# A change to a kernel

A Trainium2 kernel in raw Bass. Each change is traced through the code before it is run; then its result is given, and at the end why.

## The inputs

From the reference program:

~~~python
D_MODEL = 1024
BATCH = 1
SEQ = 1024
DEPTH = 1
CHUNK = 64
Q_BLOCK = 128
HEAD_DIM = 64
N_HEADS_FOX = 8
N_HEADS_DSA = 8
IDX_HEADS = 8
IDX_DIM = 64
TOPK_MAX = 256
ROPE_THETA = 10000.0
N_GROUPS = 4
EXPERTS_PER_GROUP = 8
N_EXPERTS = N_GROUPS * EXPERTS_PER_GROUP
TOP_K_INNER = 2
D_EXPERT = 512
EPS = 1e-6
W_FOX = N_HEADS_FOX * HEAD_DIM
W_DSA = N_HEADS_DSA * HEAD_DIM
IN_SPLITS = (W_FOX, W_FOX, W_FOX, N_HEADS_FOX,
             W_DSA, HEAD_DIM, HEAD_DIM,
             IDX_HEADS * IDX_DIM, IDX_DIM, IDX_HEADS,
             D_MODEL, D_MODEL)
IN_COLS = 3 * W_FOX + N_HEADS_FOX + W_DSA + 2 * HEAD_DIM + IDX_HEADS * IDX_DIM + IDX_DIM + IDX_HEADS + 2 * D_MODEL
N_ATTN_HEADS = 8
N_DELTA_HEADS = 8
ATTN_WIDTH = N_ATTN_HEADS * HEAD_DIM
DELTA_WIDTH = N_DELTA_HEADS * HEAD_DIM
MIX_WIDTH = ATTN_WIDTH + DELTA_WIDTH
DILATED_BRANCHES = ((128, 1), (512, 4), (2048, 16))
PAD_UNIT = 2048
N_BUCKETS = 32
MAX_DISTANCE = 2048
CONV_WIDTH = 4
NEG_INF = -1e30
def setup_inputs(seed=0):
    out = dict(first_inputs(seed))
    for name, value in second_inputs(seed + 1).items():
        if name != "x":
            out[name + "_2"] = value
    return out
def setup_inputs(seed=0):
    import zlib
    import numpy as np
    out = dict(_drawn_inputs(seed))
    spreads = {}
    factors = {'ada_b': 2.975,
     'norm1_g': 5.06,
     'norm2_g': 2.759,
     'b_gate': 8.0,
     'qn_fox': 8.0,
     'kn_fox': 8.0,
     'qn_dsa': 8.0,
     'kn_dsa': 8.0,
     'router_b_grp': 8.0,
     'router_b_exp': 8.0,
     'norm_attn_g_2': 4.325,
     'rel_bias_2': 3.257,
     'delta_norm_g_2': 8.0,
     'norm_ffn_g_2': 3.701}
    for name, (base, spread) in spreads.items():
        noise = np.random.default_rng([zlib.crc32(name.encode()), seed]).standard_normal(out[name].shape)
        drawn = base * np.exp(spread * noise) if base else spread * noise
        out[name] = __import__('jax').numpy.asarray(drawn.astype(out[name].dtype))
    for name, factor in factors.items():
        out[name] = (out[name] * factor).astype(out[name].dtype)
    return out
~~~

## The kernel

This version passes the check below. Parts that the changes do not touch are left out, as marked.

~~~python
from contextlib import ExitStack, contextmanager
import numpy as np
import concourse.bass as bass
from concourse import mybir
P = 128
S = 1024
D = 1024
NT = S // P
KD = D // P
H = 8
DH = 64
W = H * DH
# ... lines 13 to 35 left out
AX = mybir.AxisListType.X
# ... lines 37 to 53 left out
def stage(nc, g):
# ... lines 55 to 57 left out
    while numbers:
        run = sum(1 for n, number in enumerate(numbers) if number == numbers[0] + n)
# ... lines 60 to 77 left out
        last = nc.tensor.matmul(out[:, j:j + 1], row[:, j * P:(j + 1) * P], pick[:, :], start=True, stop=True)
# ... lines 79 to 90 left out
def modulation(nc, g, x_dram, space, aT, o):
    NJ = 6 * D // P
    with stage(nc, g) as ctx:
# ... lines 94 to 96 left out
        row = [aT[:, 2 + b, 0:CH] for b in range(2)]
# ... lines 98 to 116 left out
        for n, v in enumerate([g.d["c"][0], g.d["c_2"][0], g.d["norm1_g"][0], g.d["norm2_g"][0],
# ... lines 118 to 239 left out
def sparse_columns(nc, g, x_dram, o, hT, dqT, dkT, iqT, ikT, dv, wi, scratch, space, aT):
    G = H + 1
    HF = DH // 2
    REST = 3 * DH + 2 * H
    with stage(nc, g) as ctx:
        sb = lambda n, shape, dt=F32: ctx.enter_context(nc.sbuf_tensor("sc_" + n, shape, dt))
        bank = [ctx.enter_context(nc.psum_tensor(f"sc_bank{b}", [P, CH], F32)) for b in range(8)]
# ... lines 247 to 249 left out
        X, Y = ([scratch[:, n * 2 * G * DH:(n + 1) * 2 * G * DH].rearrange("p (s h d) -> p s h d", s=2, d=DH) for n in (b, b + 1)] for b in (0, 2))
# ... lines 251 to 278 left out
        def _(pe):
# ... lines 280 to 293 left out
            def flip_y(t):
                pe.wait_ge(ready, t + 1)
                for n, (s, to) in enumerate(turns):
# ... lines 297 to 300 left out
                    if to is None:
                        for j in range(2):
                            for half in (slice(0, DH), slice(DH, P)):
                                last = nc.tensor.matmul(ps[half, j, :], Y[t % 2][:, j, H, :], g.ident[:, :], start=True, stop=True)
                    else:
                        for j in range(H // 2):
                            last = nc.tensor.transpose(ps[:, j, :], Y[t % 2][:, s, 2 * j:2 * j + 2, :].rearrange("p h d -> p (h d)"), g.ident[:, :])
# ... lines 308 to 320 left out
        def _(act):
# ... lines 322 to 336 left out
            def copy_y(t):
                cols = slice(t * P, (t + 1) * P)
                for n, (s, to) in enumerate(turns):
# ... lines 340 to 348 left out
            for t in range(NT):
# ... lines 350 to 352 left out
                nc.scalar.copy(X[t % 2][:, 0, H, :], bank[4][:, 0:DH])
                nc.scalar.copy(dv[:, t, :], bank[4][:, DH:2 * DH])
                nc.scalar.copy(X[t % 2][:, 1, H, :], bank[4][:, 2 * DH:3 * DH])
                nc.scalar.copy(wi[:, t, :], bank[4][:, 3 * DH:REST]).then_inc(rest_copied, 1)
                act.wait_ge(dq_done, t + 1)
                nc.scalar.copy(X[t % 2][:, 0, 0:H, :], bank[2][:, :].rearrange("p (h d) -> p h d", d=DH)).then_inc(dq_copied, 1)
# ... lines 359 to 365 left out
                nc.scalar.copy(X[t % 2][:, 1, 0:H, :], bank[3][:, :].rearrange("p (h d) -> p h d", d=DH)).then_inc(iq_copied, 1)
# ... lines 367 to 370 left out
        def _(dve):
# ... lines 372 to 379 left out
            def rotate(t, s):
                a, b = X[t % 2][:, s, :, 0:HF], X[t % 2][:, s, :, HF:DH]
                to = Y[t % 2][:, s, :, :]
# ... lines 383 to 390 left out
            for t in range(NT):
                mine = X[t % 2][:, 0, :, :]
# ... lines 393 to 418 left out
    columns = [C_FQ, C_FK, C_FV] + list(range(C_GATE, N1, CH))
# ... lines 420 to 443 left out
def choose(nc, g, iqT, ikT, mask, hT, wi, space, aT):
    HALF = [slice(0, DH), slice(DH, P)]
    with stage(nc, g) as ctx:
# ... lines 447 to 455 left out
        row = [sb(f"row{b}", [P, CH]) for b in range(2)]
        one = sb("one", [P, 1])
# ... lines 458 to 467 left out
        columns, vectors, tasks, shares, left = side_work()
# ... lines 469 to 472 left out
        gates = [i for i, (n, t) in enumerate(tasks) if columns[n] >= C_GATE]
# ... lines 474 to 476 left out
        def _(sp):
            sp.dma_start(gate_bias[:, :], row_bcast(g.d["b_gate"][0], 2 * D)).then_inc(bias_loaded, 16)
            for i, (n, t) in enumerate(tasks):
# ... lines 480 to 490 left out
        def _(pe):
# ... lines 492 to 511 left out
            for u, (t, p) in enumerate(pairs):
# ... lines 513 to 515 left out
                for c in range(0, w_, CH):
                    n = min(CH, w_ - c)
                    for a in range(2):
                        last = nc.tensor.matmul(s_ps[a][:, c // CH, 0:n], iqT[HALF[a], p, t * P:(t + 1) * P], ikT[HALF[a], c:c + n], start=True, stop=True)
# ... lines 520 to 523 left out
        def _(act):
# ... lines 525 to 533 left out
            for u, (t, p) in enumerate(pairs):
# ... lines 535 to 616 left out
def attending(nc, g, dqT, dkT, dv, wi, mask, space, dsa, aT):
    PAIRS = H // 2
    HALF = [slice(0, DH), slice(DH, P)]
    with stage(nc, g) as ctx:
        sb = lambda n, shape, dt=F32: ctx.enter_context(nc.sbuf_tensor("ad_" + n, shape, dt))
        qk = space[:, 0:NT * 2 * W].rearrange("p (t n) -> p t n", n=2 * W)
        qkT = qk.rearrange("p t (s h n) -> p t s h n", s=2, n=P)
        by_head = lambda a: a.rearrange("p (h d) -> p h d", d=DH)
# ... lines 625 to 630 left out
        lf, tmp, before = (space[:, 13 * D + 3 * P + n * NT * H:13 * D + 3 * P + (n + 1) * NT * H].rearrange("p (t h) -> p t h", h=H) for n in range(3))
        F = space[:, 14 * D - NT * H:14 * D].rearrange("p (h t) -> p h t", t=NT)
# ... lines 633 to 663 left out
        groups, sums, lines, turn_group, share_group, n = [], None, None, {}, [], 0
        for u, (fox, t, ps) in enumerate(units):
# ... lines 666 to 688 left out
        smalls += [(gcol[half, s:s + 1], g.d[name][0].rearrange("(d u) -> d u", u=1)) for s, name in enumerate(("qn_fox", "kn_fox")) for half in HALF]
        block = ctx.enter_context(nc.Block())
        @block.sync
        def _(sp):
# ... lines 693 to 698 left out
            sp.dma_start(qk, rows(g.d["proj1"])[:, :, C_FQ:C_FQ + 2 * W]).then_inc(qk_loaded, 16)
# ... lines 700 to 722 left out
        def _(pool):
            pool.wait_ge(qk_loaded, 16)
            for t in range(NT):
                if t >= 2:
                    pool.wait_ge(q_reduced, t - 1)
                nc.gpsimd.tensor_tensor(square[t % 2], qk[:, t, :], qk[:, t, :], ALU.mult).then_inc(squared, 1)
            pool.wait_ge(q_inverted, 1)
            for t in range(NT):
                nc.gpsimd.tensor_tensor(by_head(qk[:, t, :]), by_head(qk[:, t, :]), q_stat[:, t, :].unsqueeze(2).broadcast_to([P, 2 * H, DH]), ALU.mult).then_inc(normed, 1)
# ... lines 732 to 743 left out
        def _(pe):
# ... lines 745 to 747 left out
            def scores(u):
# ... lines 749 to 755 left out
                for i, p in enumerate(ps):
                    for c in range(0, w, CH):
                        n = min(CH, w - c)
                        for a in range(2):
                            q = qkT[HALF[a], t, 0, p, :] if fox else dqT[HALF[a], p, t * P:(t + 1) * P]
                            k = qkT[HALF[a], c // P:(c + n) // P, 1, p, :] if fox else dkT[HALF[a], c:c + n]
# ... lines 762 to 765 left out
            def flips(u, n, first, blocks):
                pe.wait_ge(exped, 2 * pairs_before[u] + blocks[-1][0] + 1)
                room(n)
                for b, (i, j) in enumerate(blocks):
# ... lines 770 to 778 left out
            def values(u):
# ... lines 780 to 787 left out
                for n, p in enumerate(ps):
                    for j in range(t + 1):
                        for a in range(2):
                            h = 2 * p + a
                            to = v[:, j, h * DH:(h + 1) * DH] if fox else dv[:, j, :]
                            last = nc.tensor.matmul(o_ps[T % 2][HALF[a], p, :], to, eT[u % 2][:, (2 * n + a) * (t + 1) + j, :], start=j == 0, stop=j == t)
# ... lines 794 to 813 left out
            for u in range(U):
                if u + 1 < U:
                    scores(u + 1)
                for i, group in enumerate(groups[u]):
# ... lines 818 to 883 left out
        def _(dve):
# ... lines 885 to 916 left out
            for u in range(U):
# ... lines 918 to 947 left out
                if U_REDUCE <= u < U_REDUCE + NT:
                    t = u - U_REDUCE
                    dve.wait_ge(squared, t + 1)
                    nc.vector.tensor_reduce(q_stat[:, t, :], by_head(square[t % 2]), AX, ALU.add).then_inc(q_reduced, 1)
# ... lines 952 to 983 left out
NG, EG, NE, F = 4, 8, 32, 512
# ... lines 985 to 991 left out
HALF = P // 2
# ... lines 993 to 997 left out
def joining(nc, g, space, dsa, aT):
# ... lines 999 to 1001 left out
    with stage(nc, g) as ctx:
        sb = lambda n, shape, dt=F32: ctx.enter_context(nc.sbuf_tensor("jn_" + n, shape, dt))
        duo = [ctx.enter_context(nc.psum_tensor(f"jn_duo{b}", [P, 2, CH], F32)) for b in range(4)]
        bank = [duo[b // 2][:, b % 2, :] for b in range(8)]
# ... lines 1006 to 1021 left out
        both = sb("both", [P, NT, 2, NE])
# ... lines 1023 to 1034 left out
        CHUNKS, Q = 6 * D // CH, 32
        acc, acc_turned = sb("acc", [P, CH]), sb("acc_turned", [P, CH])
        parts, same_row = sb("parts", [P, CHUNKS, CH // Q]), sb("same_row", [P, Q])
# ... lines 1038 to 1121 left out
        def _(pe):
# ... lines 1123 to 1221 left out
            for q in range(P // Q):
                some = parts[:, :, :].rearrange("p n (j q) -> p (n j) q", q=P // Q)[:, :, q]
                last = nc.tensor.matmul(bank[4][q * Q:(q + 1) * Q, 0:CHUNKS * CH // P], same_row[:, :], some, start=True, stop=True)
            last.then_inc(summed, 1)
            bias_lines(1)
            for n, columns in enumerate((range(2 * EARLY), range(2 * EARLY, 2 * NT))):
# ... lines 1228 to 1342 left out
        def _(dve):
# ... lines 1344 to 1349 left out
            V.tensor_reduce(same_row[:, :], g.ident[:, :].rearrange("p (a i) -> p i a", i=Q), AX, ALU.add).then_inc(rows_same, 1)
# ... lines 1351 to 1376 left out
            def weigh(at, t, ks=range(KD)):
                if (at, t) in chunk_at:
# ... lines 1379 to 1393 left out
                    V.tensor_reduce(parts[:, n, :], acc_turned[:, :].rearrange("p (b i) -> p b i", i=Q), AX, ALU.add).then_inc(folded, 1)
# ... lines 1395 to 1446 left out
            chain(V.memset(ahead[:, 0, NE // 2:NE], HALF / P))
# ... lines 1448 to 1490 left out
            chain(TS(taken_off[:, :], size_rank[:, :], NE // 4 - 0.5, float(HALF), ALU.is_lt, ALU.mult))
# ... lines 1492 to 1549 left out
def experts(nc, g, ctx, space, dsa, aT, duo, affine, affine_loaded, merged, tiles):
# ... lines 1551 to 1559 left out
    act_s, act_t = (dsa[:, 7 * D + n * F:7 * D + (n + 1) * F] for n in range(2))
# ... lines 1561 to 1589 left out
        last = turns_but(sp, 1)
        more = turns_but(sp, 2)
# ... lines 1592 to 1653 left out
        turn(last, final=True)
# ... lines 1655 to 1668 left out
        def gather(at, n, b, where=2):
# ... lines 1670 to 1691 left out
    def tensor(pe):
        last_turn = turns_but(pe, 1)
        pe.sem_inc(y_done, 1)
        def up(places, ps, done):
            wide = P // len(places)
            for k in range(KD):
                for n, place in enumerate(places):
# ... lines 1699 to 1709 left out
        def down(places):
            wide = P // len(places)
            for c in range(0, D, CH):
                for k in range(F // P):
                    for n, place in enumerate(places):
# ... lines 1715 to 1763 left out
        for n, (r, h) in enumerate(lines):
# ... lines 1765 to 1767 left out
    def scalar(act):
# ... lines 1769 to 1777 left out
        with act.Fori(0, turns) as i:
            for b in range(3):
                act.wait_ge(a_done, i * 3 + (b + 1))
                act.wait_ge(acted, i * 3 + b)
                nc.scalar.activation(act_s[:, :], a_ps[:, :], ACT.Silu).then_inc(silu, 1)
# ... lines 1783 to 1794 left out
    def vector(dve):
# ... lines 1796 to 1804 left out
        def activate(n):
            dve.wait_ge(silu, n + 1)
            dve.wait_ge(b_done, n + 1)
            nc.vector.tensor_tensor(act_t[:, :], act_s[:, :], b_ps[:, :], ALU.mult).then_inc(acted, 1)
# ... lines 1809 to 1842 left out
    def did(self, instruction):
        instruction.then_inc(self.sem, 1)
    def wait(self, eng, name, t):
        if t >= 0:
            eng.wait_ge(self.sem, len(self.names) * t + self.names.index(name) + 1)
LEVELS = 5
# ... lines 1849 to 1852 left out
D_START, D_PACE = 53.0, 70.0
LOCAL_AT, LOCAL_STEP = 36.0, 2.25
# ... lines 1855 to 1864 left out
def mixer(nc, g, space):
# ... lines 1866 to 1868 left out
    with stage(nc, g) as ctx:
        sb = lambda n, shape: ctx.enter_context(nc.sbuf_tensor("mx_" + n, shape, F32))
        duo = [ctx.enter_context(nc.psum_tensor(f"mx_duo{b}", [P, 2, CH], F32)) for b in range(4)]
        bank = [duo[b // 2][:, b % 2, :] for b in range(8)]
        by_head = lambda b: b[:, :].rearrange("p (h d) -> p h d", d=DH)
# ... lines 1874 to 1901 left out
        qg, vb, kb, dw, diag, dec = (as_heads(early, n) for n in range(2, 8))
        decT, T_, vnew, o = (as_heads(late, n) for n in range(4))
        M, MT = [as_heads(late, 4 + b) for b in range(2)], [as_heads(late, 6 + b) for b in range(2)]
        qgT, wT = [sb(f"qgT{b}", pairs) for b in range(2)], [sb(f"wT{b}", pairs) for b in range(2)]
        kd, u, qk = ([sb(f"{n}{b}", heads) for b in range(2)] for n in ("kd", "u", "qk"))
        z, ssq = sb("z", heads), sb("ssq", heads)
        state = sb("state", [P, H // 2, DH])
# ... lines 1909 to 1934 left out
        pe_l = Steps(sem("pe_l"), ["kT", "qT", "qgT", "decay", "kk", "qk", "MT"] + [n for l in range(LEVELS) for n in (f"M{l}", f"MT{l}", f"up{l}")
                                  if n not in ("up0", f"MT{LEVELS - 1}")] + [f"up{LEVELS}", "u", "w", "wT"])
        act_l = Steps(sem("act_l"), ["kT", "qgT", "exp", "MT"] + rounds + ["u"])
        dve_l = Steps(sem("dve_l"), ["rhs", "diag", "qT", "sub", "M", "qk", "T"] + [n for l in range(LEVELS) for n in (f"MT{l}", f"up{l}")
                                    if n not in ("up0", f"MT{LEVELS - 1}")] + [f"up{LEVELS}", "w", "wT"])
        pool_l = Steps(sem("pool_l"), ["qg", "kd", "decT"])
        pe_s = Steps(sem("pe_s"), [n + j for j in "01" for n in ("wS", "qS", "kv", "qkv")])
        dve_s = Steps(sem("dve_s"), ["vnew0", "state0", "vnew1", "state1", "squares", "y"])
        act_s = Steps(sem("act_s"), ["o", "root"])
# ... lines 1944 to 1950 left out
        HALF = [slice(0, DH), slice(DH, P)]
# ... lines 1952 to 1958 left out
        at = B_START
# ... lines 1960 to 1971 left out
        kept = [n for n, j in enumerate(jobs) if j[1] in ("qkv", "z", "v")]
        piece = {"qkv": KD, "z": KD // 2, "v": KD // 2, "q": KD // 4, "k": KD // 4}
        place_of = {j[1:]: kept.index(n) for n, j in enumerate(jobs) if n in kept}
        done_by = lambda kind, columns=range(4): max(n for n, j in enumerate(jobs) if j[1] == kind and j[3] in columns) + 1
# ... lines 1976 to 1987 left out
        for unit, (t, ps) in enumerate(order):
# ... lines 1989 to 2003 left out
        local_at = lambda t, n: D_START + D_PACE * t + LOCAL_AT + LOCAL_STEP * n
# ... lines 2005 to 2009 left out
        for a in HALF:
# ... lines 2011 to 2014 left out
        def _(sp):
# ... lines 2016 to 2023 left out
            def halves():
                cols = [C_Z, C_Z + 256, C_VA, C_VA + 256, C_QA, C_QA + 256, C_KA, C_KA + 256]
                for n, c in enumerate(cols):
# ... lines 2027 to 2033 left out
                    else:
                        need = max(i for i, j in enumerate(jobs) if j[1] == "q" and j[3] // 2 == n % 2) + 1
# ... lines 2036 to 2038 left out
            def stores():
                for n, i in enumerate(kept):
# ... lines 2041 to 2105 left out
        def _(pe):
            mm = lambda out, a, b, start=True, stop=True: nc.tensor.matmul(out, a, b, start=start, stop=stop)
            C, X, Y, Z, S_, Q = (by_head(bank[b]) for b in range(2, 8))
# ... lines 2109 to 2121 left out
            def project():
                for n, (at, kind, t, c) in enumerate(jobs):
# ... lines 2124 to 2152 left out
            def table_sums():
# ... lines 2154 to 2158 left out
                for n, sel in enumerate((last_sel[:, 0, :], last_sel[:, 1, :], own[:, :])):
                    last = nc.tensor.matmul(bank[4][:, NT * H * n:NT * H * (n + 1)], sel, flat(tab[:, 0, :, :]), start=True, stop=True)
                last.then_inc(lasts, 1)
            def local():
                for t in range(NT):
                    k_, q_ = (qkv[:, a:a + W] for a in (W, 0))
                    yield local_at(t, 0)
# ... lines 2166 to 2171 left out
                    pe_l.did(last)
# ... lines 2173 to 2175 left out
                    pe_l.did(last)
                    yield local_at(t, 1)
                    pool_l.wait(pe, "qg", t)
                    dve_l.wait(pe, "wT", t - 1)
                    for n in range(4):
                        last = nc.tensor.transpose(Zp[:, n, :], qg[:, 2 * n:2 * n + 2, :].rearrange("p h d -> p (h d)"), g.ident[:, :])
                    pe_l.did(last)
                    yield local_at(t, 2)
                    dve_l.wait(pe, "diag", t)
                    act_l.wait(pe, "kT", t)
                    pe_l.did(mm(flat(X), square_ones[:, :], flat(diag[:, :, :])))
                    yield local_at(t, 3)
                    dve_l.wait(pe, "qT", t)
                    act_l.wait(pe, "qgT", t)
                    for par in range(2):
                        other = 1 - par
                        for hh in range(4):
                            for a in HALF:
                                kk = mm(Y[a, 2 * hh + par, :], dkT[HALF[par], hh, a], dkT[HALF[par], hh, a])
                                kq = mm(Z[a, 2 * hh + other, :], dkT[HALF[other], hh, a], dqT[HALF[other], hh, a])
                        if par == 0:
                            kk.then_inc(kk_even, 1)
                            kq.then_inc(kk_even, 1)
                            pe.wait_ge(kk_even, 2 * (t + 1))
                    pe_l.did(kk)
                    pe_l.did(kq)
                    yield local_at(t, 7)
                    dve_l.wait(pe, "M", t)
                    for h in range(H):
                        for a in HALF:
                            last = mm(X[a, h, :], M[0][a, h, :], g.ident[a, a])
                    pe_l.did(last)
                    for l in range(LEVELS):
                        a_, b_ = M[l % 2], MT[l % 2]
                        yield local_at(t, 9 + 3 * l)
                        if l == 0:
                            act_l.wait(pe, "MT", t)
                        else:
                            act_l.wait(pe, f"M{l - 1}", t)
                            dve_l.wait(pe, f"MT{l - 1}", t)
                        if l == 0:
                            for h in range(H):
                                for a in HALF:
                                    last = mm(X[a, h, :], b_[a, h, :], a_[a, h, :])
                            pe_l.did(last)
                            yield local_at(t, 10)
                            for h in range(H):
                                for a in HALF:
                                    last = mm(Y[a, h, :], a_[a, h, :], b_[a, h, :])
                            pe_l.did(last)
                        elif l < LEVELS - 1:
                            for phase in range(2):
                                for n in range(4):
                                    for r in range(2):
                                        h, to = n + 4 * phase, r ^ phase
                                        xx = mm(X[HALF[to], h, :], b_[HALF[r], h, :], a_[HALF[r], h, :])
                                        h, to = n + 4 * (1 - phase), r ^ (1 - phase)
                                        yy = mm(Y[HALF[to], h, :], a_[HALF[r], h, :], b_[HALF[r], h, :])
                                if phase == 0:
                                    xx.then_inc(first_crossed, 1)
                                    yy.then_inc(first_crossed, 1)
                                    pe.wait_ge(first_crossed, 2 * ((LEVELS - 2) * t + l))
                            pe_l.did(xx)
                            pe_l.did(yy)
                        else:
                            for n in range(4):
                                for r in range(2):
                                    mm(X[HALF[r], n, :], b_[HALF[r], n, :], a_[HALF[r], n, :])
                                    last = mm(Y[HALF[1 - r], n + 4, :], b_[HALF[r], n + 4, :], a_[HALF[r], n + 4, :])
                            pe_l.did(last)
                        if l >= 1:
                            yield local_at(t, 11 + 3 * l)
                            dve_l.wait(pe, f"up{l - 1}" if l > 1 else "T", t)
                            if l == 1:
                                dve_l.wait(pe, "qk", t)
                            for n in range(4):
                                for r in range(2):
                                    mm(Z[HALF[r], n, :], a_[HALF[r], n, :], T_[HALF[r], n, :])
                                    mm(C[HALF[1 - r], n + 4, :], a_[HALF[r], n + 4, :], T_[HALF[r], n + 4, :], stop=False)
                                for r in range(2):
                                    last = mm(C[HALF[1 - r], n + 4, :], g.ident[HALF[r], HALF[r]], T_[HALF[r], n + 4, :], start=False)
                            pe_l.did(last)
                    yield local_at(t, 25)
                    act_l.wait(pe, f"M{LEVELS - 1}", t)
                    dve_l.wait(pe, f"up{LEVELS - 1}", t)
                    for h in range(H):
                        for a in HALF:
                            last = mm(Z[a, h, :], M[LEVELS % 2][a, h, :], T_[a, h, :])
                    pe_l.did(last)
# ... lines 2265 to 2278 stand in the diff
                        last = nc.tensor.transpose(Zp[:, n, :], dw[:, 2 * n:2 * n + 2, :].rearrange("p h d -> p (h d)"), g.ident[:, :])
                    pe_l.did(last)
            def scan():
                kvp = bank[6][:, 0:256].rearrange("p (h d) -> p h d", d=DH)
                for t in range(NT):
                    for j, a in enumerate(HALF):
                        yield scan_at(t, 5 * j)
                        if j == 0:
                            dve_l.wait(pe, "wT", t)
# ... lines 2288 to 2300 stand in the diff
                                pe.wait_ge(state_even, 2 * (2 * t + j + 1))
                        pe_s.did(ws)
                        pe_s.did(qs)
                        yield scan_at(t, 5 * j + 2)
                        dve_s.wait(pe, f"vnew{j}", t)
                        pool_l.wait(pe, "kd", t)
                        for hh in range(4):
                            for par in range(2):
                                last = mm(kvp[HALF[par], hh, :], kd[t % 2][a, 2 * hh + par, :], vnew[a, 2 * hh + par, :])
                        pe_s.did(last)
# ... lines 2311 to 2317 stand in the diff
                    pe.wait_ge(e_copied[n % 2], n // 2)
            def scores(u):
                t, ps = order[u]
                w_ = (t + 1) * P
                if u == 0:
                    pe.wait_ge(copied, len(jobs))
                    dve_l.wait(pe, "wT", NT - 1)
                    act_l.wait(pe, "u", NT - 1)
                else:
                    pe.wait_ge(reduced, 2 * pairs_before[u])
                for i, p in enumerate(ps):
                    for c in range(0, w_, CH):
                        n = min(CH, w_ - c)
                        for a in range(2):
                            last = mm(s_ps[a][:, i + c // CH, 0:n], qT[HALF[a], p, t * P:(t + 1) * P], kT[HALF[a], p, c:c + n])
                            if c + n == w_:
                                last.then_inc(scored[a], 1)
            def flips(u, n, first, blocks):
                pe.wait_ge(exped, 2 * pairs_before[u] + blocks[-1][0] + 1)
                room(n)
                for b, (i, j) in enumerate(blocks):
                    last = nc.tensor.transpose(t_ps[n % 2][:, b, :], part_of(u, i)[:, j * P:(j + 1) * P], g.ident[:, :])
                last.then_inc(flipped, 1)
            def shares(T):
                n = share_group[T]
                pe.wait_ge(inverted, T + 1)
                room(n)
                for p in range(PAIRS):
                    last = nc.tensor.transpose(t_ps[n % 2][:, p, :], share[T % 2][:, p, :], g.ident[:, :])
                last.then_inc(flipped, 1)
            def values(u):
                t, ps = order[u]
                T = row_tile[u]
                pe.wait_ge(e_copied[0], (group_end[u] + 1) // 2)
                pe.wait_ge(e_copied[1], group_end[u] // 2)
                if u == 0:
                    pe.wait_ge(v_loaded[0], 16)
                    pe.wait_ge(v_loaded[1], 16)
                    act_s.wait(pe, "o", NT - 1)
                    dve_s.wait(pe, "state1", NT - 1)
                if opens(u) and T >= 2:
                    pe.wait_ge(taken, T - 1)
                for n, p in enumerate(ps):
                    for j in range(t + 1):
                        for a in range(2):
                            h = 2 * p + a
                            last = mm(o_ps[T % 2][HALF[a], p, :], v[:, j, h * DH:(h + 1) * DH], eT[u % 2][:, (2 * n + a) * (t + 1) + j, :], start=j == 0, stop=j == t)
                last.then_inc(weighted, 1)
            def dense():
                yield scan_at(NT - 1, 0.5)
                scores(0)
                yield scan_at(NT - 1, 5.5)
                scores(1)
            weave(norm(), project(), table_sums(), local(), scan(), dense())
            for unit in range(U):
                if 1 <= unit < U - 1:
                    scores(unit + 1)
                for i, group in enumerate(groups[unit]):
                    flips(unit, *group)
                    if i == min(1, len(groups[unit]) - 1) and unit >= 1:
                        values(unit - 1)
                if unit - 1 in ends:
                    shares(ends.index(unit - 1))
            shares(NT - 1)
            values(U - 1)
        def copy_group(eng, u, i, copy_):
            n, first, blocks = groups[u][i]
            eng.wait_ge(flipped, n + 1)
            if u >= 2:
                eng.wait_ge(weighted, u - 1)
            copy_(eT[u % 2][:, first:first + len(blocks), :], t_ps[n % 2][:, 0:len(blocks), :]).then_inc(e_copied[n % 2], 1)
        @block.scalar
        def _(act):
            def norm():
                chain = g.chain(act)
                for t in range(NT + 1):
                    if t < NT:
                        yield N3_PACE * (t - 1) + 1.0
                        act.wait_ge(n_loaded[t], 16)
                        if t >= 2:
# ... lines 2398 to 2406 left out
                            last = nc.scalar.activation(hT[:, k, (t - 1) * P:t * P], by_pair(bank[2])[:, k, :], ACT.Identity,
                                                        bias=shift[:, k:k + 1], scale=ngain[:, k:k + 1])
                        last.then_inc(n_low, 1)
            def project():
                chain = g.chain(act)
                for n, (at, kind, t, c) in enumerate(jobs):
                    yield at + (3.6 if kind in "zv" else 7.0) + 3.5 * B_STRETCH * (KD // piece[kind] - 1) / 2 * (at >= B_START)
                    act.wait_ge(product, n + 1)
                    ps = bank[n % 2]
                    if kind == "z" and c == 0:
                        nc.scalar.copy(ab[:, t, :], ps[:, 256:ZB])
                    if kind in ("q", "k"):
                        to = qT if kind == "q" else kT
                        nc.scalar.mul(to[:, c, t * CH:(t + 1) * CH], ps[:, :], DH ** -0.5 if kind == "q" else 1.0).then_inc(copied, 1)
                    else:
                        i = kept.index(n)
                        if i >= 4:
                            act.wait_ge(stored[i % 4], 16 * (i // 4))
                        wide_ = CH if kind == "qkv" else 256
                        nc.scalar.copy(out[i % 4][:, 0:wide_], ps[:, 0:wide_]).then_inc(copied, 1)
            def tables():
                chain = g.chain(act)
                yield A_START + 8.0
                act.wait_ge(small, 16 * len(smalls))
                act.wait_ge(to_act, 1)
                chain(nc.scalar.activation(t1[:, :, :], tz[:, :, :], ACT.Abs))
                chain(nc.scalar.activation(t1[:, :, :], t1[:, :, :], ACT.Exp, scale=-1.0))
                nc.scalar.activation(alog[:, :], alog[:, :], ACT.Exp)
                chain(nc.scalar.activation(t1[:, :, :], t1[:, :, :], ACT.Ln, bias=1.0))
                nc.scalar.activation(tab[:, 1, :, :], ab[:, :, 0:H], ACT.Sigmoid).then_inc(from_act, 1)
                yield A_START + 14.0
                act.wait_ge(to_act, 2)
                for n in (2, 3, 5, 6):
                    last = nc.scalar.activation(tab[:, n, :, :], tab[:, n, :, :], ACT.Exp)
                last.then_inc(from_act, 1)
            def conv():
                for t in range(NT):
                    for c in range(3):
                        yield prep_at(t) + 10.0 * c + 5.0
                        act.wait_ge(convolved, 3 * t + c + 1)
                        part_ = qkv[:, c * CH:(c + 1) * CH]
                        nc.scalar.activation(part_, part_, ACT.Silu).then_inc(silued, 1)
                    yield prep_at(t) + 29.0
                    act.wait_ge(p_summed, 2 * t + 2)
                    nc.scalar.activation(pstat[:, :], pstat[:, :], ACT.Sqrt, bias=g.eps[:, :]).then_inc(p_rooted, 1)
            def local():
                for t in range(NT):
                    yield local_at(t, 0.6)
                    pe_l.wait(act, "kT", t)
                    act_l.did(nc.scalar.copy(dkT[:, :, :], by_pair(bank[3])))
                    yield local_at(t, 1.6)
                    pe_l.wait(act, "qgT", t)
                    pe_s.wait(act, "qS1", t - 2)
                    act_l.did(nc.scalar.copy(qgT[t % 2][:, :, :], by_pair(bank[5])))
                    yield local_at(t, 3.6)
                    dve_l.wait(act, "sub", t)
                    nc.scalar.activation(dec[:, :, :], dec[:, :, :], ACT.Exp, scale=-1.0)
                    act_l.did(nc.scalar.activation(decT[:, :, :], decT[:, :, :], ACT.Exp))
                    yield local_at(t, 7.6)
                    pe_l.wait(act, "MT", t)
                    act_l.did(nc.scalar.copy(MT[0][:, :, :], by_head(bank[3])))
                    for l in range(LEVELS):
                        yield local_at(t, 9.6 + 3 * l)
                        pe_l.wait(act, f"M{l}", t)
                        if l < LEVELS - 1:
                            act_l.did(nc.scalar.copy(M[1 - l % 2][:, :, :], by_head(bank[3])))
                        else:
                            nc.scalar.copy(M[1 - l % 2][:, 0:4, :], by_head(bank[3])[:, 0:4, :])
                            act_l.did(nc.scalar.copy(M[1 - l % 2][:, 4:H, :], by_head(bank[4])[:, 4:H, :]))
                    yield local_at(t, 27.6)
                    pe_l.wait(act, "u", t)
                    dve_s.wait(act, "vnew1", t - 2)
                    act_l.did(nc.scalar.copy(u[t % 2][:, :, :], by_head(bank[4])))
            def scan():
                for t in range(NT):
                    late = max(scan_at(t, -3), max(j[0] for j in jobs if j[1] == "z" and j[2] == t) + 14.0)
                    if late < scan_at(t, 9.0):
                        yield late
                        act.wait_ge(z_loaded, 16 * (t + 1))
                        nc.scalar.activation(z[:, :, :], z[:, :, :], ACT.Silu).then_inc(z_ready, 1)
# ... lines 2487 to 2493 stand in the diff
                        nc.scalar.activation(z[:, :, :], z[:, :, :], ACT.Silu).then_inc(z_ready, 1)
                    if t < NT - 1:
                        yield y_at(t) + 2.0
                        root(t)
            def root(t):
                dve_s.wait(act, "squares", t)
                act_s.did(nc.scalar.activation(sstat[:, :], sstat[:, :], ACT.Sqrt, scale=1.0 / DH, bias=g.eps[:, :]))
            def exponentials(u):
                t, ps = order[u]
                T = row_tile[u]
                if T >= 2 and opens(u):
                    act.wait_ge(inverted, T - 1)
                for i in range(2 * len(ps)):
                    act.wait_ge(reduced, 2 * pairs_before[u] + i + 1)
                    nc.scalar.activation(part_of(u, i), part_of(u, i), ACT.Exp, scale=-1.0, bias=nmax[:, 4 * (u % 2) + i:4 * (u % 2) + i + 1],
                                         accum_out=total[:, T % 2, 2 * ps[0] + i:2 * ps[0] + i + 1]).then_inc(exped, 1)
            def copy_share(T):
                n = share_group[T]
                act.wait_ge(flipped, n + 1)
                nc.scalar.copy(share[T % 2], t_ps[n % 2]).then_inc(e_copied[n % 2], 1)
            def dense():
                yield scan_at(NT - 1, 4.5)
                exponentials(0)
            weave(norm(), project(), tables(), conv(), local(), scan(), dense())
            for unit in range(U):
                for i in range(len(groups[unit])):
                    if on_act(unit, i):
                        copy_group(act, unit, i, nc.scalar.copy)
                if unit + 1 < U:
                    exponentials(unit + 1)
                if unit == 0:
                    root(NT - 1)
                if unit - 1 in ends:
                    copy_share(ends.index(unit - 1))
            copy_share(NT - 1)
        @block.gpsimd
        def _(pool):
            def conv():
                yield -10.0
                nc.gpsimd.memset(psq[0:CONV - 1, :, :], 0.0).then_inc(zeroed, 1)
                yield D_START - 1.0
                pool.wait_ge(small, 16 * len(smalls))
                for t in range(NT):
                    for c in range(3):
                        i = 3 * t + c
                        yield prep_at(t) + 10.0 * c
                        pool.wait_ge(x_loaded[i % 2], 16 * CONV * (i // 2 + 1))
                        nc.gpsimd.tensor_tensor(x[i % 2][:, 0:2, :], x[i % 2][:, 0:2, :], taps[:, 0:2, c * CH:(c + 1) * CH], ALU.mult).then_inc(tapped, 1)
            def local():
                for t in range(NT):
                    by = lambda n: tab[:, n, t, :].unsqueeze(2).broadcast_to(heads)
                    head = lambda a: qkv[:, a:a + W].rearrange("p (h d) -> p h d", d=DH)
                    yield local_at(t, 0)
                    if t == 0:
                        pool.wait_ge(tabled, 1)
                    pool.wait_ge(normed, 2 * t + 2)
                    pe_l.wait(pool, "qgT", t - 1)
                    pool_l.did(nc.gpsimd.tensor_tensor(qg[:, :, :], head(0), by(2), ALU.mult))
                    yield local_at(t, 0.5)
                    pe_s.wait(pool, "kv1", t - 2)
                    pool_l.did(nc.gpsimd.tensor_tensor(kd[t % 2][:, :, :], head(W), by(3), ALU.mult))
                    yield local_at(t, 4)
                    act_l.wait(pool, "exp", t)
                    pool_l.did(nc.gpsimd.tensor_tensor(decT[:, :, :], decT[:, :, :], incl[:, :].unsqueeze(1).broadcast_to(heads), ALU.mult))
            def scan():
                for t in range(NT):
                    yield max(scan_at(t, -2), max(j[0] for j in jobs if j[1] == "z" and j[2] == t) + 15.5)
                    pool.wait_ge(z_ready, t + 1)
                    nc.gpsimd.tensor_tensor(z[:, :, :], z[:, :, :], gain[:, :].unsqueeze(1).broadcast_to(heads), ALU.mult).then_inc(z_gained, 1)
            weave(conv(), local(), scan())
        @block.vector
        def _(dve):
            TT, TS, copy, reduce = nc.vector.tensor_tensor, nc.vector.tensor_scalar, nc.vector.tensor_copy, nc.vector.tensor_reduce
            def norm():
                chain = g.chain(dve)
                yield -10.0
                nc.vector.memset(square_ones[:, :], 0.0).then_inc(cleared, 1)
                chain(TS(ngain[:, :], scale, 1.0, None, ALU.add))
                TT(ngain[:, :], ngain[:, :], gains, ALU.mult).then_inc(n_gain, 1)
                dve.wait_ge(cleared, 1)
                for a in HALF:
                    chain(nc.vector.memset(square_ones[a, a], 1.0))
                chain(nc.vector.memset(state[:, :, :], 0.0))
# ... lines 2577 to 2590 left out
            def tables():
# ... lines 2592 to 2617 left out
                for j in range(2):
                    for par in range(2):
                        chain(copy(sd[HALF[par], j, :, :], tab[HALF[par], 5 + j, :, :].rearrange("p t (h r) -> p t h r", r=2)[:, :, :, par]))
                TT(tab[:, 7, :, :], tab[:, 1, :, :], tab[:, 2, :, :], ALU.mult).then_inc(tabled, 1)
                dve.wait_ge(tabled, 1)
            def conv():
                chain = g.chain(dve)
                for t in range(NT):
                    for c in range(3):
                        i = 3 * t + c
                        X, part_ = x[i % 2], qkv[:, c * CH:(c + 1) * CH]
                        yield prep_at(t) + 10.0 * c + 1.0
                        dve.wait_ge(x_loaded[i % 2], 16 * CONV * (i // 2 + 1))
                        chain(TT(X[:, 2:4, :], X[:, 2:4, :], taps[:, 2:4, c * CH:(c + 1) * CH], ALU.mult))
                        chain(TT(X[:, 2, :], X[:, 2, :], X[:, 3, :], ALU.add))
                        yield prep_at(t) + 10.0 * c + 4.0
                        dve.wait_ge(tapped, i + 1)
                        chain(TT(X[:, 0, :], X[:, 0, :], X[:, 1, :], ALU.add))
                        if t >= 1 and c == 0:
                            pe_l.wait(dve, "qT", t - 1)
                            pool_l.wait(dve, "kd", t - 1)
                        TT(part_, X[:, 0, :], X[:, 2, :], ALU.add).then_inc(convolved, 1)
# ... lines 2640 to 2657 left out
            def local():
                chain = g.chain(dve)
                C, X, Y, Z = (by_head(bank[b]) for b in range(2, 6))
                for t in range(NT):
# ... lines 2662 to 2664 left out
                    yield local_at(t, 0)
                    dve.wait_ge(silued, 3 * t + 3)
                    dve.wait_ge(normed, 2 * t + 2)
                    pe_l.wait(dve, "w", t - 1)
                    TT(vb[:, :, :], head(2 * W), by(1), ALU.mult)
                    dve_l.did(TT(kb[:, :, :], head(W), by(7), ALU.mult))
                    dve_l.did(TT(diag[:, :, :], over(fold), by(0), ALU.mult))
                    yield local_at(t, 0.6)
                    pe_l.wait(dve, "qT", t)
                    dve_l.did(copy(dqT[:, :, :], by_pair(bank[4])))
                    yield local_at(t, 2.6)
                    pe_l.wait(dve, "decay", t)
                    chain(TT(dec[:, :, :], X, by(0), ALU.subtract))
                    chain(TS(decT[:, :, :], dec[:, :, :], 0.0, None, ALU.min))
                    dve_l.did(TS(dec[:, :, :], dec[:, :, :], 0.0, None, ALU.max))
                    yield local_at(t, 4.6)
# ... lines 2681 to 2683 left out
                    pe_l.wait(dve, "kk", t)
                    dve_l.did(TT(M[0][:, :, :], Y, dec[:, :, :], ALU.mult))
                    yield local_at(t, 6.6)
                    pe_l.wait(dve, "qk", t)
                    pool_l.wait(dve, "decT", t)
                    pe_s.wait(dve, "qkv1", t - 2)
                    dve_l.did(TT(qk[t % 2][:, :, :], Z, decT[:, :, :], ALU.mult))
                    yield local_at(t, 8.6)
                    act_l.wait(dve, "MT", t)
                    dve_l.did(TT(T_[:, :, :], MT[0][:, :, :], over(fold), ALU.add))
                    for l in range(LEVELS):
                        if l < LEVELS - 1:
                            yield local_at(t, 10.6 + 3 * l)
                            pe_l.wait(dve, f"MT{l}", t)
                            dve_l.did(copy(MT[1 - l % 2][:, :, :], Y))
                        if l >= 1:
                            yield local_at(t, 11.6 + 3 * l)
                            pe_l.wait(dve, f"up{l}", t)
                            TT(T_[:, 0:4, :], T_[:, 0:4, :], Z[:, 0:4, :], ALU.add)
                            dve_l.did(copy(T_[:, 4:H, :], C[:, 4:H, :]))
                    yield local_at(t, 25.6)
                    pe_l.wait(dve, f"up{LEVELS}", t)
                    dve_l.did(TT(T_[:, :, :], T_[:, :, :], Z, ALU.add))
                    yield local_at(t, 28.6)
                    pe_l.wait(dve, "w", t)
                    dve_l.did(copy(dw[:, :, :], X))
                    yield local_at(t, 30.6)
                    pe_l.wait(dve, "wT", t)
                    pe_s.wait(dve, "wS1", t - 2)
                    dve_l.did(copy(wT[t % 2][:, :, :], by_pair(bank[5])))
            def scan():
                chain = g.chain(dve)
                S_ = by_head(bank[6])
                kvp = bank[6][:, 0:256].rearrange("p (h d) -> p h d", d=DH)
                for t in range(NT):
                    for j, a in enumerate(HALF):
                        yield scan_at(t, 5 * j + 1)
                        pe_s.wait(dve, f"wS{j}", t)
                        if j == 0:
                            act_l.wait(dve, "u", t)
                        dve_s.did(TT(vnew[a, :, :], u[t % 2][a, :, :], S_[a, :, :], ALU.subtract))
                        pe_s.wait(dve, f"qS{j}", t)
                        chain(TT(state[:, :, :], state[:, :, :], sd[:, j, t, :].unsqueeze(2).broadcast_to([P, H // 2, DH]), ALU.mult))
                        yield scan_at(t, 5 * j + 3)
                        pe_s.wait(dve, f"kv{j}", t)
                        dve_s.did(TT(state[:, :, :], state[:, :, :], kvp, ALU.add))
# ... lines 2730 to 2735 left out
            def squares(t):
                act_s.wait(dve, "o", t)
                chain(TT(ssq[:, :, :], o[:, :, :], o[:, :, :], ALU.mult))
                dve_s.did(reduce(sstat[:, :], ssq[:, :, :], AX, ALU.add))
            def scaled_by_z(t):
                act_s.wait(dve, "root", t)
# ... lines 2742 to 2797 left out
def ending(nc, g, space):
    FT = g.d["w_gate_2"].shape[2] // P
    R = FT // 2
    G = 2 * R
# ... lines 2802 to 2805 left out
    with stage(nc, g) as ctx:
        sb = lambda n, shape: ctx.enter_context(nc.sbuf_tensor("en_" + n, shape, F32))
        bank = [ctx.enter_context(nc.psum_tensor(f"en_bank{b}", [P, CH], F32)) for b in range(8)]
        by_tile = lambda b: b[:, :].rearrange("p (k n) -> p k n", n=P)
        more, x3 = sb("more", [P, (FT - 16) * S]), sb("x3", [P, NT, D])
# ... lines 2811 to 2866 left out
        load_at = {key: n for n, key in enumerate(loads)}
        a_at = {(m, k): R * n + k for n, m in enumerate((2, 1, 5, 7, 6)) for k in range(R)}
        b_at = {(m, k): R * n + k for n, m in enumerate((4, 1, 3, 7, 6)) for k in range(R)}
# ... lines 2870 to 2876 left out
        def _(sp):
# ... lines 2878 to 2898 left out
            for n, (m, k, (j, half)) in enumerate(loads):
# ... lines 2900 to 3069 left out
        def _(act):
# ... lines 3071 to 3099 left out
            for i in range(G):
                r, s = i // 2, i % 2
                C = [[act_block(a, b, r) if s == 0 else part[:, 2 * a + b, :] for b in range(2)] for a in range(2)]
# ... lines 3103 to 3144 left out
        def _(dve):
# ... lines 3146 to 3221 left out
            for i in range(G):
                r, s = i // 2, i % 2
                C = [[act_block(a, b, r) if s == 0 else part[:, 2 * a + b, :] for b in range(2)] for a in range(2)]
# ... lines 3225 to 3296 left out
            for n, m in enumerate(PASSES[:-1]):
# ... lines 3298 to 3326 left out
    same = i[:, None] // CK == i[None, :] // CK
# ... lines 3328 to 3339 left out
        d, at = S - 1 - j, (j // SPAN, j % SPAN)
# ... lines 3341 to 3347 left out
def program(nc, d):
    with ExitStack() as ctx:
        scratch = lambda name, shape, dt=F32: nc.dram_tensor(name, shape, dt).ap()
# ... lines 3351 to 3374 left out
        with ExitStack() as first:
            aT = first.enter_context(nc.sbuf_tensor("aT", [P, KD, S], F32))
            dsa = first.enter_context(nc.sbuf_tensor("dsa", [P, H // 2 * S + mask_offset(NT)], F32))
# ... lines 3378 to 3402 left out
~~~

## The check

Each version is built for the chip and then run in the instruction-level simulator with its race detector on. The run must end, and the outputs must be finite and agree with the reference within bounds. A version can fail by a data race, a semaphore race, a deadlock, NaN or inf, wrong values, a read of memory that it has not written, or a refusal by the build. The simulator fills memory that was never written with NaN and refuses most reads of bytes that still belong to an earlier tile.

## Change 1, to the kernel above

~~~diff
--- before.py
+++ after.py
@@ -2265,14 +2265,11 @@
                     yield local_at(t, 27)
                     dve_l.wait(pe, f"up{LEVELS}", t)
                     for h in range(H):
-                        for a in HALF:
-                            last = mm(Y[a, h, :], T_[a, h, :], vb[a, h, :])
-                    pe_l.did(last)
-                    yield local_at(t, 28)
-                    for h in range(H):
-                        for a in HALF:
-                            last = mm(X[a, h, :], T_[a, h, :], kb[a, h, :])
-                    pe_l.did(last)
+                        for r, a in enumerate(HALF):
+                            uu = mm(Y[a, h, :], T_[a, h, :], vb[a, h, :])
+                            ww = mm(X[HALF[1 - r], h, :], T_[a, h, :], kb[a, h, :])
+                    pe_l.did(uu)
+                    pe_l.did(ww)
                     yield local_at(t, 30)
                     dve_l.wait(pe, "w", t)
                     for n in range(4):
@@ -2288,13 +2285,14 @@
                             dve_s.wait(pe, "state1", t - 1)
                         else:
                             dve_s.wait(pe, "state0", t)
+                            pe_s.wait(pe, "qkv0", t)
                         if j == 0:
                             act_s.wait(pe, "o", t - 1)
                         for par in range(2):
                             other = 1 - par
                             for hh in range(4):
-                                ws = mm(S_[a, 2 * hh + par, :], wT[t % 2][HALF[par], hh, a], state[HALF[par], hh, :])
-                                qs = mm(Q[a, 2 * hh + other, :], qgT[t % 2][HALF[other], hh, a], state[HALF[other], hh, :], start=par + hh == 0, stop=False)
+                                ws = mm(S_[a, 2 * hh + par, :], wT[t % 2][HALF[par], hh, HALF[1 - j]], state[HALF[par], hh, :])
+                                qs = mm(Q[HALF[j ^ other], 2 * hh + other, :], qgT[t % 2][HALF[other], hh, a], state[HALF[other], hh, :], start=j + hh == 0, stop=False)
                             if par == 0:
                                 ws.then_inc(state_even, 1)
                                 qs.then_inc(state_even, 1)
@@ -2311,7 +2309,7 @@
                         yield scan_at(t, 5 * j + 3)
                         pe_s.wait(pe, f"qS{j}", t)
                         for h in range(H):
-                            last = mm(Q[a, h, :], qk[t % 2][a, h, :], vnew[a, h, :], start=False, stop=h == H - 1)
+                            last = mm(Q[HALF[j ^ h % 2], h, :], qk[t % 2][a, h, :], vnew[a, h, :], start=False, stop=j == 1 and h >= H - 2)
                         pe_s.did(last)
             def room(n):
                 if n >= 2:
@@ -2487,7 +2485,10 @@
                     yield scan_at(t, 9.0)
                     pe_s.wait(act, "qkv1", t)
                     dve_s.wait(act, "y", t - 1)
-                    act_s.did(nc.scalar.copy(o[:, :, :], by_head(bank[7])))
+                    Q = by_head(bank[7])
+                    for r, a in enumerate(HALF):
+                        nc.scalar.copy(o[a, 1::2, :], Q[HALF[1 - r], 1::2, :])
+                    act_s.did(nc.scalar.copy(o[:, 0::2, :], Q[:, 0::2, :]))
                     if late >= scan_at(t, 9.0):
                         yield late
                         act.wait_ge(z_loaded, 16 * (t + 1))
~~~

### Trace

1. The hunks, in order.
   - Hunk A, PE `local`: the "u" and "w" loops merge. u stays in `Y[a]` (bank 4). w goes to `X[HALF[1 - r]]` (bank 3), halves swapped. `yield local_at(t, 28)` is gone. The `pe_l` increments go on `uu` and `ww`.
   - Hunk B, PE `scan`: a self wait on "qkv0" for j == 1. `ws` reads wT columns `HALF[1 - j]`. `qs` writes `Q[HALF[j ^ other]]` (bank 7) with `start=j + hh == 0`.
   - Hunk C: the qkv matmul writes `Q[HALF[j ^ h % 2]]`, with a new `stop`.
   - Hunk D, ACT `scan`: the copy of bank 7 into `o` becomes three copies, two of which move between halves.

2. Hunk A, row tiles. For r=0, `uu` is row half 0 to column half 0 of bank 4, and `ww` is row half 0 to column half 1 of bank 3. For r=1, `uu` is row 1 to half 1 of bank 4, and `ww` is row 1 to half 0 of bank 3. Do two row tiles meet in one bank and quadrant? Bank 4 half 0 takes row 0 only and half 1 row 1 only; bank 3 half 0 takes row 1 only and half 1 row 0 only. The Trainium skill's PSUM page makes different row tiles of one tiling mode in one bank × quadrant a collision; none meet here.

3. Hunk A against earlier accesses. Bank 3 last held level 4's X. ACT read it, and PE passed `act_l.wait(pe, f"M{LEVELS - 1}", t)` before up5; that ACT step also read bank 4's heads 4 to 7. Then `dve_l.wait(pe, f"up{LEVELS}", t)` follows PE's own up5, so no level-4 matmul is still in flight with a different row tile. Writing w sooner therefore meets no open reader.

4. Hunk A, semaphores. `Steps` lists "u", "w", "wT" in that order, and the increments come on `uu` then `ww`. ACT's wait for "u" can pass while the last `ww` runs, but `ww` is in bank 3 and ACT reads bank 4. All earlier `uu` are issued before the last one, and the skill's TensorE page says MATMULs complete in program order even across tiles. DVE's `pe_l.wait(dve, "w", t)` covers bank 3. For `vb`, `kb` at t+1, DVE waits "w" of t, which follows every read of both. Each output has a single start/stop matmul, so a start clearing bits in its half harms nothing already written.

5. Hunk A to B, values. `copy(dw[:, :, :], X)` keeps the swap: partitions 64-127 of `dw` hold chunk 0, partitions 0-63 chunk 1. The transpose `dw[:, 2 * n:2 * n + 2, :]` into `Zp[:, n, :]` turns partitions into columns, so wT columns 64-127 are chunk 0. `ws` reads `HALF[1 - j]`: for j=0 columns 64-127. That is the right chunk, shape [64, 64], and the result goes to `S_[a]`, beside `u[a]`, which was not swapped. The subtraction in `vnew[a]` lines up.

6. Hunk B, where qs lands. With j=0: par=0 has other=1, row 1, half 1, odd heads; par=1 has other=0, row 0, half 0, even heads. With j=1: odd heads go from row 1 to half 0, even heads from row 0 to half 1. Across both trips each half receives eight distinct heads. qkv at j uses the same half: odd h gives `j ^ 1`, even h gives j. Sums meet their own partials.

7. Start bits. Is anything accumulated onto stale data, or cleared too early? At j=0, hh=0 there is a start in half 1 (head 1) and another in half 0 (head 0), each the first write of its half for this t. The remaining j=0 writes find clear columns and overwrite. qkv0 adds to odd columns in half 1 and even columns in half 0. At j=1 there is no start: half 0 odd columns and half 1 even columns are still clear, so `qs` overwrites; then qkv1 adds. Had a start remained at j=1 it would have cleared bits; as written it does not occur. The last writes are h=7 into half 0 and h=6 into half 1, and `h >= H - 2` puts a stop on both.

8. Row tiles in bank 7. Within j=0, par=0 (row 1) touches half 1 and par=1 (row 0) half 0. qkv0 is row 0 in both halves, so it follows row 1 in half 1: `pe_s.wait(pe, f"qS{j}", t)` orders it, and `state_even` already waited for the row-1 group. At j=1, `qs` with row 1 enters half 0 where qkv0 wrote with row 0. The new wait "qkv0" covers this: it is position 4 of 8, value 8t+4 (4 at t=0, 60 at t=7), raised by the last qkv0 matmul. qkv1, row 1 in half 1 after row 0's `qs`, waits qS1. At t+1, j=0 waits act "o" of t, which waited for qkv1.

9. Could the self wait hang? The generator issues qkv0 at `5 * j + 3` with j=0, before the j=1 trip, and qkv0 depends on vnew0, which needs wS0 and u. No dependence leads forward to j=1. It closes.

10. Bank 6: `S_` keeps its partitions and rows; only the weight columns moved. `kd`, `state` and `kvp` are untouched. The wT overwrite waits wS1 of t-2, still the last reader.

11. Bank 7 span. Half 1 is now opened at j=0 instead of j=1. The printed PE work between uses banks 0 and 1 (project) and 2 to 5 (local). What `s_ps` maps to is left out; before the change bank 7 was already occupied by half 0 throughout that span.

12. Hunk D, values: chunk r's odd heads sit in `Q[HALF[1 - r]]` and are copied to `o[HALF[r], 1::2]`; evens are straight. Operands are [64, 4, 64] on both sides, fp32, with starts at 0 and 64, dim 0 stepping one partition. Is a differing input and output partition legal on ScalarE? The skill does not state a rule for this engine; its VectorE model judges inputs and outputs by separate start quadrants. Each operand carries its own start address, and 64 partitions fit from either start. Nothing printed refuses it.

13. Hunk D, order. Three copies write disjoint parts of `o`; only the last increments `act_s`. ScalarE's queue is strict FIFO, and ACT's level-4 pair of copies uses one increment in the same manner. `dve_s.wait(act, "y", t - 1)` precedes all three, so old `o` is free, and `pe_s.wait(act, "qkv1", t)` covers both halves. PE's next bank 7 write waits for the increment after the third copy. `Q` is a local name bound just before use.

14. Weighing: no fault was found. The riskiest new access is `qs` at j=1, row 1, into the half that qkv0 wrote from row 0; `pe_s.wait(pe, "qkv0", t)` closes it. What remains is the half-crossing ScalarE copy's legality. The change is expected to pass.

Verdict before the run: it passes the check (chance of passing: 87 in 100).

### Result

The version passed the check.

## Why change 1 passed

A near version failed with a data race:

~~~text
PsumBankConflict: PSUM bank conflict (core 0): PE WRITE(mx_duo3) and the earlier PE WRITE(mx_duo3) both use PSUM bank 7, partitions 0-31, and nothing orders them: the earlier instruction is PE instruction #4733 and engine PE is only synchronized with PE instructions through #4718. PSUM collision: two Tensor Engine matmuls from different row tiles (stationary operands at SBUF partitions 0 and 64, tiling mode 64x64) write the same PSUM bank quadrant (partitions 0-63 and 0-63) without ordering. The PE array runs different row tiles of one tiling mode concurrently; on trn2 this is NRT error 1004 (PSUM_COLLISION) at 4 or more fp32 columns per matmul and silently wrong sums at 1-2 columns.
[cut]
~~~

From that version to this one:

~~~diff
--- before.py
+++ after.py
@@ -2286,4 +2286,5 @@
                         else:
                             dve_s.wait(pe, "state0", t)
+                            pe_s.wait(pe, "qkv0", t)
                         if j == 0:
                             act_s.wait(pe, "o", t - 1)
~~~

The easiest place to break was PSUM bank 7 at the turn from j=0 to j=1. `qkv0` multiplies from row half 0 (`qk[t % 2][a, h, :]` with `a = HALF[0]`) and, with `Q[HALF[j ^ h % 2], h, :]`, writes even heads to half 0 and odd heads to half 1. At j=1 the first `qs` group (par=0, other=1) reads `state[HALF[1]]`, a second row tile, and writes `Q[HALF[j ^ other]]`, which is half 0 again.

`dve_s.wait(pe, "state0", t)` does not order the two: state0 follows `kv0`, and `qkv0` is issued after `kv0`. Only `pe_s.wait(pe, "qkv0", t)` does. The near version lacks exactly that line, and its message names bank 7, row tiles at partitions 0 and 64, and partitions 0-63 for both writes. The pair is likely `qkv0` on even heads against `qs` at j=1; the message gives an id, not the source lines.

The deciding rule is in the message and the PSUM page alike: different row tiles of one tiling mode may not write one bank quadrant unordered. Before the change, `Q[a, ...]` kept `qkv0` in half 0 and j=1 in half 1, so the two shared no quadrant.

The trace in hindsight. The forecast was right. Step 8 decided it: it found row 1 entering half 0 after row 0's `qkv0`, and named the self wait, at value 8t+4 (4 at t=0, 60 at t=7; recounted from the `pe_s` list, right). The pass settles, for the builder and the simulator, step 12's open question about the half-crossing ScalarE copies; step 12 rested on no stated rule, and the chip's behaviour there is not run. Step 11 left the mapping of `s_ps` unseen; the pass shows no conflict there in the simulator.

To carry over. When matmul outputs are moved to other partition halves of a PSUM bank, list for each half the row tile of every consecutive writer, and wherever the row tile changes between writers of one tiling mode find a wait, direct or through another engine, or an explicit drain, that follows the earlier writer itself.
